# A change to a kernel

A Trainium2 kernel in raw Bass. Each change is traced through the code before it is run; then its result is given, and at the end why.

## The inputs

From the reference program:

~~~python
D_MODEL = 1024
BATCH = 1
SEQ = 256
DEPTH = 2
MEM_LEN = 256
MLA_HEADS = 8
MLA_NOPE = 64
MLA_ROPE = 32
MLA_V = 64
Q_LORA = 384
KV_LORA = 256
ROPE_THETA = 10000.0
Q_BLOCK = 128
HG_HEADS = 4
HG_KDIM = 128
HG_VDIM = 128
HG_CHUNK = 64
MEM_HEADS = 4
MEM_HDIM = 128
D_FF = 2816
N_BRANCH = 3
NORM_EPS = 1e-6
MLA_QK = MLA_NOPE + MLA_ROPE
HG_K = HG_HEADS * HG_KDIM
HG_V = HG_HEADS * HG_VDIM
MEM_W = MEM_HEADS * MEM_HDIM
IN_SPLITS = (Q_LORA, KV_LORA, MLA_ROPE, HG_K, HG_K, HG_V, HG_V, MEM_W, N_BRANCH * D_MODEL)
D_IN = sum(IN_SPLITS)
PLE_DIM = 256
NEG_INF = -1e30
NUM_BUCKETS = 32
MAX_DISTANCE = 128
A_HEADS = 4
A_HEAD_DIM = 64
A_QBLOCK = 128
B_HEADS = 8
B_GROUPS = 2
B_REP = B_HEADS // B_GROUPS
B_HEAD_DIM = 64
B_CMP_LEN = 32
B_CMP_STRIDE = 16
B_CMP_HIDDEN = 256
B_SEL_BLOCK = 64
B_SEL_TOPK = 16
B_WINDOW = 512
B_QBLOCK = 64
B_SEL_FORCE = 1e6
C_HEADS = 8
C_GROUPS = 2
C_REP = C_HEADS // C_GROUPS
C_HEAD_DIM = 64
C_WINDOW = 128
C_QBLOCK = 128
def setup_inputs(seed=0):
    out = dict(first_inputs(seed))
    for name, value in second_inputs(seed + 1).items():
        if name != "x":
            out[name + "_2"] = value
    return out
def setup_inputs(seed=0):
    import zlib
    import numpy as np
    out = dict(_drawn_inputs(seed))
    spreads = {}
    factors = {'ffn1_norm': 4.054,
     'mix_norm': 3.247,
     'q_lat_norm': 8.0,
     'kv_lat_norm': 8.0,
     'hg_out_norm': 6.089,
     'mem_norm': 8.0,
     'ffn2_norm': 4.488,
     'diff_subln_2': 2.749,
     'nsa_cmp_pos_2': 2.927,
     'swa_sinks_2': 8.0}
    for name, (base, spread) in spreads.items():
        noise = np.random.default_rng([zlib.crc32(name.encode()), seed]).standard_normal(out[name].shape)
        drawn = base * np.exp(spread * noise) if base else spread * noise
        out[name] = jnp.asarray(drawn.astype(out[name].dtype))
    for name, factor in factors.items():
        out[name] = (out[name] * factor).astype(out[name].dtype)
    return out
~~~

## The kernel

This version passes the check below. Parts that the changes do not touch are left out, as marked.

~~~python
import numpy as np
import concourse.bass as bass
from concourse import mybir
from concourse.alu_op_type import AluOpType as ALU
from contextlib import ExitStack
REGION_WORDS = 26420
FP = mybir.dt.float32
FR = mybir.dt.float32r
I32 = mybir.dt.int32
ACT = mybir.ActivationFunctionType
AX = mybir.AxisListType
P = 128
T = 256
NT = T // P
D = 1024
DK = D // P
FF = 2816
FK = FF // P
DEPTH = 2
# ... lines 20 to 24 left out
HG_H, CHUNK = 4, 64
# ... lines 26 to 29 left out
BUCKETS, BIAS_H = 32, 20
LAM_INIT = [0.8 - 0.6 * float(np.exp(-0.3 * l)) for l in range(DEPTH)]
TURN = (6.28125, 0.001934051513671875, 2.0 * float(np.pi) - 6.28125 - 0.001934051513671875)
NORMED_1 = DEPTH * (DK + 3 + 2 + 1) + DK
# ... lines 34 to 39 stand in the diff
PLACES = len(BASE) + len(OVERLAYS)
PARTS = (8, 8, 6)
C_Q, C_KV, C_KR, C_HQ, C_HF, C_HI, C_HG, C_MQ, C_GATE = 0, 384, 640, 672, 1184, 1696, 2208, 2720, 3232
# ... lines 43 to 49 left out
    def add(self, name, k=1):
        before = self.n.get(name, 0)
        self.n[name] = before + k
        return before
def constants():
# ... lines 55 to 75 left out
    freq = np.zeros((P, 1), np.float32)
# ... lines 77 to 82 left out
    half = BUCKETS // 2
# ... lines 84 to 94 left out
    mask_rows = np.zeros((P, BIAS_H), np.float32)
# ... lines 96 to 134 left out
        self.slab_first = {}
# ... lines 136 to 138 left out
        self.before = []
        self.after = []
# ... lines 141 to 159 left out
    def slab(self, last, dmas=1, split=False, words=SLOT, places=BASE):
        s = len(self.slab_last)
        place = min(places, key=self.free_at)
        before = self.latest[place]
# ... lines 164 to 212 left out
def make_plan():
    pl = Plan()
    def ffn(name, places, mixed=False):
        pl.slabs(name + ".in", [2], split=True, places=places)
        pl.products(name + ".norm", 1)
        pl.slabs(name + ".in", [2] * (FK - 1), split=True, places=places)
        for q in range(DK // 2):
            for t, kt in enumerate(PARTS):
                over = places[len(BASE):] if mixed and q == DK // 2 - 1 and t >= len(PARTS) - len(places) + len(BASE) else places
                pl.slabs(name + ".out", [2 if t == len(PARTS) - 1 else 0], split=True, words=kt * 256, places=over)
                if t < len(PARTS) - 1:
                    pl.part_read(len(pl.slab_last) - 1)
    def attention(name, kind, places=BASE):
        _, _, f, _, n = attention_numbers(pl.total, kind)
        pl.slab_first[name] = len(pl.slab_last)
# ... lines 228 to 231 left out
        L = f"1.{l}."
# ... lines 233 to 266 left out
        L = f"2.{l}."
# ... lines 268 to 296 left out
def build(nc, w, vec_places, out, scratch_rows):
    pl = make_plan()
    first, slab_first = pl.first, pl.slab_first
    cst = constant_places()
    n_cst, n_vec = w["cst"].shape[1], w["vec"].shape[1]
# ... lines 302 to 304 left out
    with ctx:
        def sb(name, shape, dt=FP):
            return ctx.enter_context(nc.sbuf_tensor(name, shape, dt))
        def sem(name):
            return ctx.enter_context(nc.semaphore(name))
        cst_sb = sb("cst_sb", [P, n_cst])
        vec_sb = sb("vec_sb", [P, n_vec])
        X = sb("X", [P, DK, T])
        U = sb("U", [P, DK, T])
# ... lines 314 to 320 left out
        V = sb("V", [P, T])
        RSTD = sb("RSTD", [P, T])
        COS = sb("COS", [P, T])
        SIN = sb("SIN", [P, T])
        SILU = sb("SILU", [P, 2, T])
        TMP = sb("TMP", [P, 2, 512])
        LB = sb("LB", [P, 6, HG_H])
        LAM = sb("LAM", [P, 6, DEPTH])
        TAB = sb("TAB", [P, BIAS_H])
        MX = sb("MX", [P, 2, 3, 2])
        SUM = sb("SUM", [P, 2, 3, 2])
        region_base = (nc.sbuf_base + 31) // 32 * 32
        REGION = sb("REGION", [P, REGION_WORDS])
# ... lines 334 to 354 left out
        ACC, SQX = U[:, DK - 1, :], U[:, DK - 2, :]
# ... lines 356 to 360 left out
        S = region(3, 2, 2, 260)
# ... lines 362 to 374 left out
        HQ, HGT, VH = region(HG_H, T), region(HG_H, T), region(NT, 512)
# ... lines 376 to 380 left out
        AT = region(HG_H, 3, P)
        RESET = REGION[:, used[0] - HG_H * 3 * P:used[0] - HG_H * 3 * P + HG_H * T]
# ... lines 383 to 395 left out
        WIN = region(BIAS_H, T)
# ... lines 397 to 399 left out
        ROWS = sb("ROWS", [P, 512])
        product_done = sem("product_done")
# ... lines 402 to 408 stand in the diff
        scratch_out = sem("scratch_out")
        result_out = sem("result_out")
# ... lines 411 to 417 stand in the diff
        u_full = sem("u_full")
        u_high = sem("u_high")
# ... lines 420 to 439 left out
        result_ready = sem("result_ready")
# ... lines 441 to 446 left out
        def con(name, n, rows=slice(0, P)):
            return cst_sb[rows, cst[name]:cst[name] + n]
        def vec(name, n, rows=slice(0, P)):
            return vec_sb[rows, vec_places[name]:vec_places[name] + n]
# ... lines 451 to 484 left out
            def to(self, s):
                while self.q < len(pl.splits) and pl.splits[self.q] <= s:
                    self.emit(pl.splits[self.q])
                    self.q += 1
        def wide(a, shape):
# ... lines 490 to 499 stand in the diff
                    if before in pl.part:
                        sp.wait_ge(part_read, pl.part[before])
                    else:
                        wait_product(sp, pl.slab_last[before])
                if pl.after[s] is not None:
                    wait_product(sp, pl.after[s])
            def load(s, *pairs):
                room(s)
                for dst, src in pairs:
                    sp.dma_start(dst, src).then_inc(weights_in[pl.place[s]], 16)
            def rows(a):
                return a.rearrange("(k p) n -> p k n", p=P)
# ... lines 512 to 517 stand in the diff
                for q in range(DK // 2):
                    k0 = 0
                    for kt in PARTS:
                        load(s, (slot(s, kt, 256), rows(wo[k0 * P:(k0 + kt) * P, q * 256:(q + 1) * 256])))
                        k0 += kt
                        s += 1
# ... lines 524 to 532 left out
            for l, L in enumerate(block1):
                ffn(L + "ffn1", w["w_ffn1_in"][l], w["w_ffn1_out"][l])
# ... lines 535 to 553 left out
            for l, L in enumerate(block2):
                ffn(L + "ffn1", w["ffn1_wi_2"][l], w["ffn1_wo_2"][l])
                wi = w["w_in_2"][l]
                for i, (kind, c, n, _) in enumerate(WIN2):
# ... lines 558 to 571 left out
                    if i in CMP_AFTER:
                        j = CMP_AFTER[i]
                        s = slab_first[L + f"cmp{j}"]
                        load(s, (slot(s, DK, 256), rows(w["nsa_cmp_w1_2"][l, j // 2][j % 2 * D:(j % 2 + 1) * D, :])))
# ... lines 576 to 579 left out
                gate = [wi[:, D_GATE + b * D:D_GATE + (b + 1) * D] for b in range(3)]
# ... lines 581 to 589 left out
                quarters(L + "wout", w["w_out_2"][l])
                ffn(L + "ffn2", w["ffn2_wi_2"][l], w["ffn2_wo_2"][l])
# ... lines 592 to 600 stand in the diff
                wait_product(pool, first[L + f"pairs{LEVELS}"])
                pool.dma_start(HX, w["memT"].rearrange("(k p) t -> p k t", p=P)).then_inc(mem_in, 16)
                if l == 0:
                    wait_evicted(pool, first["bias"])
                    _, _, f, _, _ = attention_numbers(first[L + "mla"], "mla")
                    for i in range(BIAS_WRITES):
                        wait_product(pool, f[i * len(f) // BIAS_WRITES])
                        n = P // BIAS_WRITES
                        pool.dma_start(scratch_rows[i * n:(i + 1) * n].rearrange("r h i -> h r i"),
                                       ROWS[0:BIAS_H, :].unsqueeze(1).broadcast_to([BIAS_H, n, 2 * T])).then_inc(scratch_out, 16)
            pool.wait_ge(scratch_out, 16 * BIAS_WRITES)
            for i in range(BIAS_READS):
                wait_product(pool, first["1.final.norm"] + 1 + 8 * i)
                n = BIAS_H // BIAS_READS
                wins = bass.AP(tensor=scratch_rows.tensor, offset=P - 1 + i * n * 2 * T,
                               ap=[[BIAS_H * 2 * T - 1, P], [2 * T, n], [1, T]])
# ... lines 617 to 621 left out
        def _(pe):
# ... lines 623 to 626 left out
            def product(n, groups, after=None):
                wait_room(pe, n)
                for o, terms in groups:
                    for i, (a, b) in enumerate(terms):
                        last = nc.tensor.matmul(o, a, b, start=i == 0, stop=i == len(terms) - 1)
                last.then_inc(product_done, 1)
# ... lines 633 to 641 left out
            def product_first(n, s, groups):
# ... lines 643 to 645 left out
                for j, (o, (wh, wl), cols) in enumerate(groups):
                    for i, (a, b) in enumerate(((wh, UH), (wl, UH), (wh, UL))):
                        if j == 0 and i == 1:
                            wait_split(pe, s)
                        for k in range(DK):
                            if j == 0 and i != 1:
                                pe.wait_ge(u_high if i == 0 else u_low, u + k + 1)
                            last = nc.tensor.matmul(o, a[:, k, cols], b[:, k, :], start=i == 0 and k == 0, stop=i == 2 and k == DK - 1)
                last.then_inc(product_done, 1)
            def u_parts():
                pe.wait_ge(u_low, tally.add("u", DK) + DK)
            def norm(n, squares, kt):
                pe.wait_ge(squares_ready, tally.add("squares_ready") + 1)
                tally.add("normed", kt)
                product(n, [(bank(n, 0, T), [(ones, squares[:, k, :]) for k in range(kt)])])
            def norm_x(n, tiles=DK):
                pe.wait_ge(squares_ready, tally.add("squares_ready") + 1)
                tally.add("normed", tiles)
                product(n, [(bank(n, 0, T), [(ones, ACC)])])
            def ffn(name):
# ... lines 666 to 668 left out
                for j in range(FK):
# ... lines 670 to 675 left out
                    for side in range(2):
# ... lines 677 to 679 left out
                        for i, (a, b) in enumerate(((wh, UH), (wl, UH), (wh, UL))):
                            if opening and i == 1:
                                wait_split(pe, s)
                            for k in range(DK):
                                if opening and i != 1:
                                    pe.wait_ge(u_high if i == 0 else u_low, u + k + 1)
                                last = nc.tensor.matmul(bank(n, 0, T), a[:, k, side * P:(side + 1) * P], b[:, k, :],
# ... lines 687 to 692 stand in the diff
                    n = first[name + ".out"] + 2 * q
                    k0 = 0
                    for t, kt in enumerate(PARTS):
                        wh, wl = parts(s, kt, 256)
                        wait_split(pe, s)
                        for side in range(2):
                            if t == 0:
                                wait_room(pe, n + side)
                            for k in range(kt):
                                if q == side == 0:
                                    pe.wait_ge(hidden_low, hidden + k0 + k + 1)
                                for a, b in ((wh, HH), (wl, HH), (wh, HL)):
                                    last = nc.tensor.matmul(bank(n + side, 0, T), a[:, k, side * P:(side + 1) * P], b[:, k0 + k, :],
                                                            start=k0 + k == 0 and a is wh and b is HH, stop=k0 + k == FK - 1 and b is HL)
                            if t == len(PARTS) - 1:
                                last.then_inc(product_done, 1)
                        if t < len(PARTS) - 1:
                            last.then_inc(part_read, 1)
# ... lines 711 to 722 left out
            def quarters(name, act, count=4):
                for i in range(count):
                    s = slab_first[name] + i
                    (wait_split if act is UP else wait_weights)(pe, s)
# ... lines 727 to 733 left out
            def attention(name, kind, scores, values):
# ... lines 735 to 737 left out
                for i in range(-2, units):
                    if i >= 0:
                        pe.wait_ge(probs_ready, base + i + 1)
                        qt, par = i % 2, i % 2
                        for b in range(n_t):
# ... lines 743 to 751 left out
                            for src, dst in gr:
                                last = nc.tensor.transpose(dst, src, ident)
                            last.then_inc(product_done, 1)
# ... lines 755 to 763 left out
                    if 0 <= i + 1 < units:
                        for j in range(DK // units):
# ... lines 766 to 768 left out
                            product(f[i + 1] + j, [(bank(f[i + 1] + j, 0, T),
                                                    [(slot(sl, DK, 256)[:, k, m % 2 * P:(m % 2 + 1) * P], U[:, k, :]) for k in range(DK)])])
                    if i >= 0:
# ... lines 772 to 774 left out
                        for rows, c, terms in values(i):
                            for j, (v, b, c0, kn) in enumerate(terms):
# ... lines 777 to 783 stand in the diff
                def pairs(level):
                    pe.wait_ge(pair_ready, l * (LEVELS + 1) + level + 1)
# ... lines 786 to 789 left out
                    for tt in ((0, 1) if level < LEVELS else (0,)):
                        n = first[L + f"pairs{level}"] + tt
                        q = slice(tt * P, tt * P + P) if level < LEVELS else slice(P, 2 * P)
                        product(n, [(bank(n, h * P, h * P + P), [(left[:, h, tt * P:tt * P + P], right[:, h, q])])
                                    for h in range(HG_H)])
                for i, (c, width, count) in enumerate(WIN1):
                    n, s = first[L + f"win{i}"], slab_first[L + f"win{i}"]
                    if c == C_KR:
                        wait_weights(pe, s)
                        product(n, [(bank(n)[64:96, 0:T], [(slot(s, DK, width)[:, k, :], U[:, k, :]) for k in range(DK)])])
# ... lines 800 to 815 left out
                if l == 0:
                    pe.wait_ge(setup_done, 1)
# ... lines 818 to 847 left out
                for i in range(2):
                    n = first[L + "hg.o"] + i
                    wait_room(pe, n)
                    for g in range(2):
                        h = 2 * i + g
                        nc.tensor.matmul(bank(n, g * T, g * T + T), VH[:, 0, h * P:h * P + P], AT[:, h, 0:2, :], start=True, stop=False)
                        last = nc.tensor.matmul(bank(n, g * T + P, g * T + T), VH[:, 1, h * P:h * P + P], AT[:, h, 2, :], start=False, stop=True)
                    last.then_inc(product_done, 1)
                quarters(L + "hg.gate0", UP, 2)
                pe.wait_ge(squares_ready, tally.add("squares_ready") + 1)
# ... lines 858 to 900 left out
            for l, L in enumerate(block2):
# ... lines 902 to 957 left out
                pe.wait_ge(squares_ready, tally.add("squares_ready") + 1)
# ... lines 959 to 1004 left out
        def _(act):
            tally = Tally()
            def link(ins):
                ins.then_inc(act_step, 1)
                act.wait_ge(act_step, tally.add("act_step") + 1)
            def half_tanh(n, dst, src):
                wait_product(act, n)
                nc.scalar.activation(dst, src, ACT.Tanh, scale=0.5).then_inc(evicted[n % BANKS], 1)
# ... lines 1013 to 1015 left out
            def norm(v=V, r=RSTD):
                act.wait_ge(mean_ready, tally.add("mean_ready") + 1)
                link(nc.scalar.activation(r, v, ACT.Ln))
                nc.scalar.activation(r, r, ACT.Exp, scale=-0.5).then_inc(rstd_ready, 1)
            def norm_x(n):
                wait_product(act, n)
                nc.scalar.activation(RSTD[:], bank(n, 0, T), ACT.Ln, bias=con("eps", 1), scale=1.0 / D).then_inc(evicted[n % BANKS], 1)
                wait_evicted(act, n)
                nc.scalar.activation(RSTD[:], RSTD[:], ACT.Exp, scale=-0.5).then_inc(rstd_ready, 1)
# ... lines 1025 to 1027 left out
            def split_high(m, gain):
                nc.scalar.activation(UH[:, m, :], X[:, m, :], ACT.Copy, scale=gain[:, m:m + 1]).then_inc(u_high, 1)
            feed = Feed(feed_high)
            def norm_u(n, s):
                feed.to(s)
                norm_x(n)
                full = tally.add("u_full", DK)
                for k in range(DK):
# ... lines 1036 to 1042 stand in the diff
                    for i in (2 * j, 2 * j + 1):
                        act.wait_ge(hidden_full, hidden + i + 1)
                        nc.scalar.activation(HH[:, i, :], HF[:, i % 2, :], ACT.Copy).then_inc(hidden_high, 1)
                feed.to(s0 + 1)
                for j in range(FK // 2):
                    n = p0 + 4 * j + (j > 0)
                    feed.to(s0 + 2 * j + 2)
                    if j == 0:
                        norm_x(first[name + ".norm"])
                    for side in range(2):
                        wait_evicted(act, n + side)
                        nc.scalar.activation(SILU[:, side, :], SILU[:, side, :], ACT.Silu).then_inc(gate_done, 1)
                    feed.to(s0 + 2 * j + 3)
                    hidden_parts(j)
                s = slab_first[name + ".out"]
                for q in range(DK // 2):
                    for t in range(len(PARTS)):
                        if q < DK // 2 - 1 or t == 0:
# ... lines 1061 to 1066 stand in the diff
                            split_high(m, gain)
            def attention(name, kind, scale=1.0, merged=None):
                units, n_s, n_t, n_b = ATTN[kind]
# ... lines 1070 to 1075 left out
                for i in range(units + 1):
                    if i < units:
                        qt = par = i % 2
                        act.wait_ge(max_ready, base + i + 1)
                        for b in range(n_b):
# ... lines 1081 to 1083 left out
                            for g in range(2):
                                src = bank(s[i])[:, g * T:(g + 1) * T] if kind == "mem" else S[:, b, par, g, 0:nk]
                                last = nc.scalar.activation(S[:, b, par, g, 0:nk], src, ACT.Exp, bias=MX[:, par, b, g:g + 1],
                                                            scale=scale, accum_out=SUM[:, par, b, g:g + 1])
                        last.then_inc(evicted[s[i] % BANKS] if kind == "mem" else exp_done, 1)
                    if i >= 1:
# ... lines 1090 to 1092 left out
                        for b in range(n_t):
                            cmp = kind == "B" and b == 0
                            keys = 1 if cmp else NT if kind == "mem" else u % 2 + 1
                            c = (1 if kind == "A" else 2) * keys * P
                            rows = slice(0, blocks(u % 2)) if cmp else slice(0, P)
                            evict(t[u] + b, PT[rows, b, u % 2, 0:c], bank(t[u] + b)[rows, 0:c])
# ... lines 1099 to 1113 stand in the diff
                        feed.to(following)
                    if m == 4:
# ... lines 1116 to 1128 stand in the diff
                    feed.to(slab_first[L + f"win{i}"] + 1)
                    if i == 4:
                        act.wait_ge(hg_vec, tally.add("hg_vec") + 1)
                        link(nc.scalar.activation(HB, HA, ACT.Exp, scale=-1.0))
                        nc.scalar.activation(HB, HB, ACT.Ln, bias=1.0).then_inc(hg_act, 1)
                    if i == 5:
                        act.wait_ge(hg_vec, tally.add("hg_vec") + 1)
                        if l == 0:
                            nc.scalar.activation(HK, HK, ACT.Exp).then_inc(hg_act, 1)
                        else:
                            for h in range(HG_H):
                                k = HK[:, h * T:(h + 1) * T]
                                last = nc.scalar.activation(k, k, ACT.Exp, bias=LB[:, 4, h:h + 1])
                            last.then_inc(hg_act, 1)
                            act.wait_ge(hg_vec, tally.add("hg_vec") + 1)
                            link(nc.scalar.activation(HB, HA, ACT.Exp, scale=-1.0))
                            nc.scalar.activation(HB, HB, ACT.Ln, bias=1.0).then_inc(hg_act, 1)
                    if i >= PAIRS_AFTER:
                        level = i - PAIRS_AFTER
                        act.wait_ge(hg_vec, tally.add("hg_vec") + 1)
                        nc.scalar.activation(HX[:, level % 2, :], HX[:, level % 2, :], ACT.Exp).then_inc(hg_act, 1)
# ... lines 1150 to 1206 left out
            for l, L in enumerate(block2):
                ffn(L + "ffn1", slab_first[L + "win0"])
                norm_u(first[L + "mix.norm"], slab_first[L + "win0"])
                for i, (kind, c, width, count) in enumerate(WIN2):
# ... lines 1211 to 1217 left out
                                tile = (c - c0) // (64 if kind == "pairs" else P)
# ... lines 1219 to 1242 left out
                    if i in GELU_AFTER:
                        act.wait_ge(gelu_vec, tally.add("gelu_vec") + 1)
                        nc.scalar.activation(GY, GY, ACT.Exp, scale=-2.0 * (2.0 / np.pi) ** 0.5).then_inc(gelu_act, 1)
# ... lines 1246 to 1269 left out
        def _(dve):
            tally = Tally()
            v_ = nc.vector
            def link(ins):
                ins.then_inc(vec_step, 1)
                dve.wait_ge(vec_step, tally.add("vec_step") + 1)
# ... lines 1276 to 1280 left out
            def add_squares(m):
                if m == 0:
                    link(v_.tensor_tensor(ACC, X[:, 0, :], X[:, 0, :], ALU.mult))
                    return
                link(v_.tensor_tensor(SQX, X[:, m, :], X[:, m, :], ALU.mult))
                added = v_.tensor_tensor(ACC, ACC, SQX, ALU.add)
                if m < DK - 1:
                    link(added)
                else:
                    added.then_inc(squares_ready, 1)
            def add_to_x(name, factor, m):
                n = first[name] + m
                wait_product(dve, n)
                v_.scalar_tensor_tensor(X[:, m, :], bank(n, 0, T), factor, X[:, m, :], ALU.mult, ALU.add)\
                  .then_inc(evicted[n % BANKS], 1)
                wait_evicted(dve, n)
                add_squares(m)
            def take_low(s):
                dve.wait_ge(weights_high, pl.split[s] + 1)
                v_.tensor_tensor(split_ap(s, part_low(s)), raw_ap(s), split_ap(s, part_high(s)).bitcast(FP), ALU.subtract)\
                  .then_inc(weights_low, 1)
            feed = Feed(take_low)
            def norm_u(gain, s):
                u = tally.add("u_high", DK)
                norm_x(gain, U, done=u_full)
                feed.to(s)
                for k in range(DK):
                    dve.wait_ge(u_high, u + k + 1)
                    v_.tensor_tensor(UL[:, k, :], U[:, k, :], UH[:, k, :].bitcast(FP), ALU.subtract).then_inc(u_low, 1)
                feed.to(s + 1)
            def split_low(m, gain):
# ... lines 1312 to 1318 stand in the diff
                    wait_product(dve, n)
                    v_.tensor_tensor(dst, bank(n, 0, T), RSTD[:], ALU.mult).then_inc(evicted[n % BANKS], 1)
                def hidden_parts(j):
                    for i in (2 * j, 2 * j + 1):
                        dve.wait_ge(hidden_high, hidden + i + 1)
                        v_.tensor_tensor(HL[:, i, :], HF[:, i % 2, :], HH[:, i, :].bitcast(FP), ALU.subtract).then_inc(hidden_low, 1)
                feed.to(s0 + 1)
                for j in range(FK // 2):
                    n = p0 + 4 * j + (j > 0)
                    feed.to(s0 + 2 * j + 2)
                    if j == 0:
                        dve.wait_ge(rstd_ready, tally.add("rstd_ready") + 1)
                    for side in range(2):
                        scaled(SILU[:, side, :], n + side)
                    if j > 0:
                        hidden_parts(j - 1)
                    n = p0 + 4 * j + 3
                    scaled(TMP[:, 0, 0:T], n)
                    feed.to(s0 + 2 * j + 3)
                    scaled(TMP[:, 1, 0:T], n + 1)
                    for side in range(2):
                        i = 2 * j + side
                        wait_evicted(dve, n + side)
                        dve.wait_ge(gate_done, hidden + i + 1)
                        if i >= 2:
                            dve.wait_ge(hidden_low, hidden + i - 1)
                        v_.tensor_tensor(HF[:, side, :], SILU[:, side, :], TMP[:, side, 0:T], ALU.mult).then_inc(hidden_full, 1)
                hidden_parts(FK // 2 - 1)
                s = slab_first[name + ".out"]
                for q in range(DK // 2):
                    for t in range(len(PARTS)):
                        if q < DK // 2 - 1 or t == 0:
# ... lines 1351 to 1356 stand in the diff
                            split_low(m, gain)
            def project_out(name, gain, following):
                for m in range(DK):
# ... lines 1360 to 1364 left out
                    split_low(m, gain)
            def merge(name, start=False, end=False):
                for m in range(DK):
# ... lines 1368 to 1372 left out
                    else:
                        v_.scalar_tensor_tensor(TMP[:, m % 2, 0:T], g, 1.0, bank(n, 0, T), ALU.add, ALU.mult).then_inc(evicted[n % BANKS], 1)
                        wait_evicted(dve, n)
                        link(v_.tensor_tensor(MRG[:, m, :], MRG[:, m, :], TMP[:, m % 2, 0:T], ALU.add))
# ... lines 1377 to 1381 left out
            def attention(name, kind, scale, window=None, lam=None, sinks=None):
# ... lines 1383 to 1417 left out
                def scale_probs(i):
# ... lines 1419 to 1435 left out
                    for b in range(n_b):
                        nk = blocks(qt) if kind == "B" and b == 0 else T if kind == "mem" else (qt + 1) * P
                        for g in range(2):
                            p = S[:, b, par, g, 0:nk]
                            last = v_.tensor_scalar(p, p, SUM[:, par, b, g:g + 1], None, ALU.mult)
                    last.then_inc(probs_ready, 1)
# ... lines 1442 to 1458 left out
            def group_norm(name, squares, count, slabs=()):
                v_.tensor_tensor(squares, OT, OT, ALU.mult).then_inc(squares_ready, 1)
                for s in slabs[:1]:
                    feed.to(s)
                for i in range(2):
                    n = first[name] + i
                    wait_product(dve, n)
                    v_.tensor_scalar(TMP[:, i, :], bank(n), 1.0 / count, EPS, ALU.mult, ALU.add)\
                      .then_inc(evicted[n % BANKS], 1)
                    wait_evicted(dve, n)
                v_.tensor_copy(TMP[:, 0, 0:1], TMP[:, 0, 0:1]).then_inc(mean_ready, 1)
# ... lines 1470 to 1479 stand in the diff
                    link(v_.tensor_scalar(n, n, -12582912.0, None, ALU.add))
                    link(v_.scalar_tensor_tensor(r, n, -TURN[0], a, ALU.mult, ALU.add))
# ... lines 1482 to 1517 stand in the diff
                HA, HB = HX[:, 0, :], HX[:, 1, :]
                if l > 0:
                    link(v_.memset(RESET, 1.0))
                    link(v_.memset(RESET.rearrange("p (c t) -> p c t", t=CHUNK)[:, :, 0:1], 0.0))
                for i in range(4):
                    feed.to(win0 + i + 1)
# ... lines 1524 to 1526 left out
                feed.to(win0 + 5)
                dve.wait_ge(hg_act, tally.add("hg_act") + 1)
                link(v_.scalar_tensor_tensor(GS, Z, 0.0, HB, ALU.min, ALU.subtract))
                v_.tensor_tensor(HK, GS, Z, ALU.subtract).then_inc(hg_vec, 1)
                feed.to(win0 + 6)
                dve.wait_ge(hg_act, tally.add("hg_act") + 1)
                g = GS
                if l > 0:
                    for h in range(HG_H):
                        c = slice(h * T, (h + 1) * T)
# ... lines 1537 to 1546 left out
                v_.tensor_tensor_scan(GC, RESET, src, 0.0, ALU.mult, ALU.add).then_inc(pair_ready, 1)
                dve.wait_ge(pair_ready, l * (LEVELS + 1) + 1)
                def exponents(level):
                    x = HX[:, level % 2, :]
                    if level < 6:
# ... lines 1552 to 1556 left out
                        v_.tensor_tensor(xv[:, :, 0, :], pivot, gv[:, :, 0, :], ALU.subtract).then_inc(hg_vec, 1)
# ... lines 1558 to 1562 left out
                    if level == 6:
# ... lines 1564 to 1566 left out
                        v_.tensor_tensor(xv[:, :, 2, :], end(2), gv[:, :, 2, :], ALU.subtract).then_inc(hg_vec, 1)
# ... lines 1568 to 1596 left out
                def mean_square(n, count):
                    wait_product(dve, n)
                    v_.tensor_scalar(V[:], bank(n, 0, T), 1.0 / count, EPS, ALU.mult, ALU.add).then_inc(evicted[n % BANKS], 1)
                    wait_evicted(dve, n)
                    v_.tensor_copy(V[:, 0:1], V[:, 0:1]).then_inc(mean_ready, 1)
# ... lines 1602 to 1606 left out
                for level in range(LEVELS + 1):
                    if level < LEVELS:
                        feed.to(win0 + PAIRS_AFTER + level + 1)
                        if level >= 2:
                            wait_product(dve, first[L + f"pairs{level - 1}"] + 1)
                        exponents(level)
                    if level == LATENTS_AFTER - PAIRS_AFTER:
# ... lines 1614 to 1616 left out
                        v_.tensor_tensor(LATENT_SQ[:, 0:3, :], CQ, CQ, ALU.mult).then_inc(squares_ready, 1)
                        v_.tensor_tensor(LATENT_SQ[:, 3:5, :], CKV, CKV, ALU.mult).then_inc(squares_ready, 1)
# ... lines 1619 to 1625 left out
                wait_evicted(dve, first[L + f"pairs{LEVELS}"])
# ... lines 1627 to 1644 left out
                v_.tensor_tensor(TMP[64:96, 0, 0:T], bank(n)[64:96, 0:T], SIN[64:96, :], ALU.mult).then_inc(evicted[n % BANKS], 1)
# ... lines 1646 to 1659 left out
                v_.tensor_tensor(MEM_SQ, MEM, MEM, ALU.mult).then_inc(squares_ready, 1)
# ... lines 1661 to 1681 left out
            for l, L in enumerate(block2):
                ffn(L + "ffn1", slab_first[L + "win0"])
                norm_u(vec(f"norm_g{l}1", DK), slab_first[L + "win0"])
                win0 = slab_first[L + "win0"]
                feed.to(win0 + 1)
                for kv in range(2):
# ... lines 1688 to 1692 left out
                    for half in range(2):
                        dst = (BLK, BLK2)[kv][:, 8 * half:8 * half + 8, :].rearrange("p l (g n) -> p l g n", g=2)
                        tok = src[:, :, 16 * half:16 * half + 240].rearrange("p g (n l two) -> p l g n two", l=8, two=2)[:, :, :, :, 0]
                        pos = vec(f"pos{l}{kv}", 16)[:, 8 * half:8 * half + 8].unsqueeze(2).unsqueeze(3).broadcast_to([P, 8, 2, 15])
                        last = v_.tensor_tensor(dst, tok, pos, ALU.add)
                    last.then_inc(blocks_ready, 1)
# ... lines 1699 to 1738 left out
                v_.tensor_tensor(OT, OT, TMP[:].rearrange("p a (b t) -> p (a b) t", t=T), ALU.mult).then_inc(normed, 1)
# ... lines 1740 to 1748 left out
                for m in range(DK):
# ... lines 1750 to 1753 left out
                    v_.tensor_tensor(X[:, m, :], X[:, m, :], GATE[:, m, :], ALU.add).then_inc(ple_added, 1)
# ... lines 1755 to 1782 left out
~~~

## The check

Each version is built for the chip and then run in the instruction-level simulator with its race detector on. The run must end, and the outputs must be finite and agree with the reference within bounds. A version can fail by a data race, a semaphore race, a deadlock, NaN or inf, wrong values, a read of memory that it has not written, or a refusal by the build. The simulator fills memory that was never written with NaN and refuses most reads of bytes that still belong to an earlier tile. The race detector takes semaphore waits and drains, with what follows from them, as order. Queue order serves between TensorE's matmuls and transposes, except in the row-tile case below; on another engine it does not order a compute instruction's write after an earlier compute instruction's read, whatever the distance. It also counts as data races, when nothing orders them, two engines on one PSUM bank and 32-partition quadrant, reads included; two matmuls from different row tiles of one tiling mode into one bank and quadrant; and two Pool instructions in which different Q7 cores both read or both write the same 16 partitions, the cores being counted from each operand's start partition. A wait on an engine's compute instruction covers its earlier compute instructions. Most reads of SBUF or PSUM bytes last written under another tensor's name are refused, padding included.

## Change 1, to the kernel above

~~~diff
--- before.py
+++ after.py
@@ -34,6 +34,7 @@
 BANKS = 8
 BIAS_WRITES, BIAS_READS = 8, 4
 SLOT = 2048
+GAINS = 8
 BASE = (0, 1, 2)
 OVERLAYS = {3: 11312, 4: 15408, 5: 19504, 6: 0, 7: 4096}
 FEED_1, FEED_2, MIX, SIDE, ENDS = BASE + (3, 4, 5), BASE + (3, 4), BASE + (6, 7), BASE + (3,), BASE + (3, 5)
@@ -402,7 +403,10 @@
         evicted = [sem(f"evicted{b}") for b in range(BANKS)]
         weights_in = [sem(f"weights_in{i}") for i in range(PLACES)]
         inputs_in = sem("inputs_in")
+        constants_read = sem("constants_read")
+        gains_in = sem("gains_in")
         x_in = sem("x_in")
+        x_squared = sem("x_squared")
         mem_in = sem("mem_in")
         layer_in = sem("layer_in")
         windows_in = sem("windows_in")
@@ -411,7 +415,6 @@
         setup_done = sem("setup_done")
         angle_ready = sem("angle_ready")
         rope_ready = sem("rope_ready")
-        lambda_ready = sem("lambda_ready")
         squares_ready = sem("squares_ready")
         weights_high = sem("weights_high")
         weights_low = sem("weights_low")
@@ -490,10 +493,14 @@
             return a.broadcast_to(shape)
         @block.sync
         def _(sp):
-            sp.dma_start(COS[64:96, :].bitcast(I32), w["pos"]).then_inc(inputs_in, 16)
-            sp.dma_start(cst_sb[:], w["cst"]).then_inc(inputs_in, 16)
-            sp.dma_start(vec_sb[:], w["vec"]).then_inc(inputs_in, 16)
-            sp.dma_start(X[:], w["xT"].rearrange("(k p) t -> p k t", p=P)).then_inc(x_in, 16)
+            sp.dma_start(vec_sb[:, 0:GAINS], w["vec"][:, 0:GAINS]).then_inc(gains_in, 16)
+            for i in range(2):
+                half = w["xT"][i * D // 2:(i + 1) * D // 2].rearrange("(k p) t -> p k t", p=P)
+                sp.dma_start(X[:, i * DK // 2:(i + 1) * DK // 2, :], half).then_inc(x_in, 16)
+            def constants_in():
+                sp.dma_start(cst_sb[:], w["cst"]).then_inc(constants_read, 16)
+                sp.dma_start(COS[64:96, :].bitcast(I32), w["pos"]).then_inc(inputs_in, 16)
+                sp.dma_start(vec_sb[:, GAINS:n_vec], w["vec"][:, GAINS:n_vec]).then_inc(inputs_in, 16)
             def room(s):
                 before = pl.before[s]
                 if before is not None:
@@ -512,6 +519,8 @@
             def ffn(name, wi, wo):
                 s = slab_first[name + ".in"]
                 for j in range(FK):
+                    if s + j == 2:
+                        constants_in()
                     c = j // 2 * 256 + j % 2 * FF
                     load(s + j, (slot(s + j, DK, 256), rows(wi[:, c:c + 256])))
                 s = slab_first[name + ".out"]
@@ -592,9 +601,10 @@
                 s = slab_first[L + "ple.p"]
                 load(s, (slot(s, 2, D), rows(w["w_ple_2"][l])))
                 quarters(L + "ple.gate", w["w_ple_gate_2"][l])
-            sp.wait_ge(result_ready, DK)
-            sp.dma_start(out.rearrange("(k p) t -> p k t", p=P), U[:]).then_inc(result_out, 16)
-            sp.wait_ge(result_out, 16)
+            for k in range(0, DK, 2):
+                sp.wait_ge(result_ready, k + 2)
+                sp.dma_start(out[k * P:(k + 2) * P].rearrange("(k p) t -> p k t", p=P), U[:, k:k + 2, :]).then_inc(result_out, 16)
+            sp.wait_ge(result_out, 16 * DK // 2)
         @block.gpsimd
         def _(pool):
             for l, L in enumerate(block1):
@@ -687,6 +697,7 @@
                                                         start=i == 0 and k == 0, stop=i == 2 and k == DK - 1)
                         last.then_inc(product_done, 1)
                     if j == 0:
+                        pe.wait_ge(constants_read, 16)
                         norm_x(first[name + ".norm"], 0)
                 s = slab_first[name + ".out"]
                 for q in range(DK // 2):
@@ -777,7 +788,6 @@
                                 last = nc.tensor.matmul(bank(o[i])[rows, c:c + P], v, PT[0:kn, b, par, c0:c0 + P],
                                                         start=j == 0, stop=j == len(terms) - 1)
                         last.then_inc(product_done, 1)
-            pe.wait_ge(inputs_in, 48)
             for l, L in enumerate(block1):
                 ffn(L + "ffn1")
                 norm_x(first[L + "mix.norm"], 0)
@@ -1036,7 +1046,7 @@
                     act.wait_ge(u_full, full + k + 1)
                     nc.scalar.activation(UH[:, k, :], U[:, k, :], ACT.Copy).then_inc(u_high, 1)
                 feed.to(s + 1)
-            def ffn(name, then, gain=None):
+            def ffn(name, then, gain=None, setup=None):
                 s0, p0 = slab_first[name + ".in"], first[name + ".in"]
                 hidden = tally.add("hidden", FK)
                 def hidden_parts(j):
@@ -1061,6 +1071,8 @@
                             feed.to(s + len(PARTS) * q + t + 2)
                     if q == DK // 2 - 1 and then is not None:
                         feed.to(then)
+                    if setup is not None:
+                        setup(q)
                     if gain is not None:
                         for m in (2 * q, 2 * q + 1):
                             wait_evicted(act, first[name + ".out"] + m)
@@ -1099,15 +1111,16 @@
                     if i < units:
                         for j in range(n_f):
                             half_tanh(f[i] + j, GATE[:, i * n_f + j, :], bank(f[i] + j, 0, T))
-            def tables():
-                act.wait_ge(angle_ready, 1)
-                nc.scalar.activation(SIN[64:96, :], SIN[64:96, :], ACT.Sin)
-                nc.scalar.activation(COS[64:96, :], COS[64:96, :], ACT.Sin).then_inc(rope_ready, 1)
-                act.wait_ge(angle_ready, 2)
-                link(nc.scalar.activation(LB[:, 2, :], LB[:, 1, :], ACT.Exp, scale=-1.0))
-                nc.scalar.activation(LB[:, 2, :], LB[:, 2, :], ACT.Ln, bias=1.0).then_inc(rope_ready, 1)
-                act.wait_ge(angle_ready, 3)
-                nc.scalar.activation(LAM[:, 2:4, :], LAM[:, 0:2, :], ACT.Exp).then_inc(lambda_ready, 1)
+            def tables(q):
+                if q == 1:
+                    act.wait_ge(angle_ready, 1)
+                    nc.scalar.activation(SIN[64:96, :], SIN[64:96, :], ACT.Sin)
+                    nc.scalar.activation(COS[64:96, :], COS[64:96, :], ACT.Sin).then_inc(rope_ready, 1)
+                if q == 2:
+                    act.wait_ge(angle_ready, 2)
+                    link(nc.scalar.activation(LB[:, 2, :], LB[:, 1, :], ACT.Exp, scale=-1.0))
+                    nc.scalar.activation(LAM[:, 2:4, :], LAM[:, 0:2, :], ACT.Exp)
+                    nc.scalar.activation(LB[:, 2, :], LB[:, 2, :], ACT.Ln, bias=1.0).then_inc(rope_ready, 1)
             def project_out(name, gain, following):
                 for m in range(DK):
                     if m == 2:
@@ -1116,13 +1129,14 @@
                         feed.to(following + 1)
                     wait_evicted(act, first[name] + m)
                     split_high(m, gain)
-            act.wait_ge(inputs_in, 48)
-            act.wait_ge(x_in, 16)
+            act.wait_ge(gains_in, 16)
             for m in range(DK):
+                act.wait_ge(x_in, 16 * (m * 2 // DK + 1))
                 split_high(m, vec("ffn1_norm0", DK))
-            tables()
+            feed.to(slab_first["1.0.ffn1.in"])
+            nc.scalar.activation(U[:], X[:], ACT.Square).then_inc(x_squared, 1)
             for l, L in enumerate(block1):
-                ffn(L + "ffn1", slab_first[L + "win0"])
+                ffn(L + "ffn1", slab_first[L + "win0"], setup=tables if l == 0 else None)
                 norm_u(first[L + "mix.norm"], slab_first[L + "win0"])
                 HA, HB = HX[:, 0, :], HX[:, 1, :]
                 for i, (c, width, count) in enumerate(WIN1):
@@ -1312,7 +1326,7 @@
                 dve.wait_ge(u_high, tally.add("u_high") + 1)
                 v_.scalar_tensor_tensor(UL[:, m, :], X[:, m, :], gain[:, m:m + 1], UH[:, m, :].bitcast(FP), ALU.mult, ALU.subtract)\
                   .then_inc(u_low, 1)
-            def ffn(name, then, gain=None):
+            def ffn(name, then, gain=None, setup=None):
                 s0, p0 = slab_first[name + ".in"], first[name + ".in"]
                 hidden = tally.add("hidden", FK)
                 def scaled(dst, n):
@@ -1351,6 +1365,8 @@
                             feed.to(s + len(PARTS) * q + t + 2)
                     if q == DK // 2 - 1 and then is not None:
                         feed.to(then)
+                    if setup is not None:
+                        setup(q)
                     for m in (2 * q, 2 * q + 1):
                         add_to_x(name + ".out", 0.5, m)
                         if gain is not None:
@@ -1470,10 +1486,13 @@
                 for s in slabs[1:]:
                     feed.to(s)
                 dve.wait_ge(rstd_ready, tally.add("rstd_ready") + 1)
-            def tables():
-                link(v_.tensor_copy(V[64:96, :], COS[64:96, :].bitcast(I32)))
-                link(v_.tensor_scalar(V[64:96, :], V[64:96, :], con("freq", 1, slice(64, 96)), None, ALU.mult))
-                for table, turn in ((SIN, 0.0), (COS, 0.25)):
+            def tables(q):
+                if q == 0:
+                    dve.wait_ge(inputs_in, 32)
+                    link(v_.tensor_copy(V[64:96, :], COS[64:96, :].bitcast(I32)))
+                    link(v_.tensor_scalar(V[64:96, :], V[64:96, :], con("freq", 1, slice(64, 96)), None, ALU.mult))
+                if q < 2:
+                    table, turn = ((SIN, 0.0), (COS, 0.25))[q]
                     a, n, r = V[64:96, :], TMP[64:96, 0, T:2 * T], table[64:96, :]
                     link(v_.tensor_scalar(n, a, 1.0 / (2.0 * np.pi), turn, ALU.mult, ALU.add))
                     link(v_.tensor_scalar(n, n, 12582912.0, None, ALU.add))
@@ -1482,36 +1501,43 @@
                     link(v_.scalar_tensor_tensor(r, n, -TURN[1], r, ALU.mult, ALU.add))
                     link(v_.scalar_tensor_tensor(r, n, -TURN[2], r, ALU.mult, ALU.add))
                     link(v_.tensor_scalar(r, r, turn * 2.0 * np.pi, None, ALU.add))
-                    link(v_.tensor_scalar(r, r, 3.1415925, -3.1415925, ALU.min, ALU.max))
-                v_.memset(RESET, 1.0).then_inc(angle_ready, 1)
-                link(v_.tensor_tensor(LB[:, 0, :], vec("lb1", HG_H), vec("lb0", HG_H), ALU.subtract))
-                v_.scalar_tensor_tensor(LB[:, 1, :], LB[:, 0, :], -1.0, LB[:, 0, :], ALU.mult, ALU.max).then_inc(angle_ready, 1)
-                dve.wait_ge(rope_ready, 2)
-                link(v_.scalar_tensor_tensor(LB[:, 3, :], LB[:, 0, :], 0.0, LB[:, 2, :], ALU.min, ALU.subtract))
-                link(v_.tensor_tensor(LB[:, 4, :], LB[:, 3, :], LB[:, 0, :], ALU.subtract))
-                link(v_.tensor_tensor(LB[:, 5, :], LB[:, 4, :], LB[:, 3, :], ALU.subtract))
-                for l in range(DEPTH):
-                    pairs = vec(f"lambda{l}", 256).rearrange("p (a b d) -> p a b d", a=2, b=2)
-                    prod = TMP[:, l, 0:P].rearrange("p (a d) -> p a d", a=2)
-                    link(v_.tensor_tensor(prod, pairs[:, :, 0, :], pairs[:, :, 1, :], ALU.mult))
-                    link(v_.reduce_sum(LAM[:, 0:2, l], prod, AX.X))
-                v_.memset(RESET.rearrange("p (c t) -> p c t", t=CHUNK)[:, :, 0:1], 0.0).then_inc(angle_ready, 1)
-                dve.wait_ge(lambda_ready, 1)
-                link(v_.tensor_tensor(LAM[:, 4, :], LAM[:, 3, :], LAM[:, 2, :], ALU.subtract))
-                for l in range(DEPTH):
-                    link(v_.tensor_scalar(LAM[:, 5, l:l + 1], LAM[:, 4, l:l + 1], -LAM_INIT[l], None, ALU.add))
-                v_.tensor_copy(TAB[0:BUCKETS, :], vec("rel_bias", BIAS_H, slice(0, BUCKETS)))
-                v_.tensor_copy(TAB[BUCKETS:BUCKETS + 2, :], con("mask_rows", BIAS_H, slice(BUCKETS, BUCKETS + 2))).then_inc(setup_done, 1)
-            dve.wait_ge(inputs_in, 48)
-            tables()
-            dve.wait_ge(x_in, 16)
-            for m in range(DK):
-                add_squares(m)
+                    last = v_.tensor_scalar(r, r, 3.1415925, -3.1415925, ALU.min, ALU.max)
+                    if q == 0:
+                        link(last)
+                    else:
+                        last.then_inc(angle_ready, 1)
+                if q == 2:
+                    v_.memset(RESET, 1.0)
+                    link(v_.tensor_tensor(LB[:, 0, :], vec("lb1", HG_H), vec("lb0", HG_H), ALU.subtract))
+                    link(v_.scalar_tensor_tensor(LB[:, 1, :], LB[:, 0, :], -1.0, LB[:, 0, :], ALU.mult, ALU.max))
+                    for l in range(DEPTH):
+                        pairs = vec(f"lambda{l}", 256).rearrange("p (a b d) -> p a b d", a=2, b=2)
+                        prod = TMP[:, l, 0:P].rearrange("p (a d) -> p a d", a=2)
+                        link(v_.tensor_tensor(prod, pairs[:, :, 0, :], pairs[:, :, 1, :], ALU.mult))
+                        link(v_.reduce_sum(LAM[:, 0:2, l], prod, AX.X))
+                    v_.memset(RESET.rearrange("p (c t) -> p c t", t=CHUNK)[:, :, 0:1], 0.0).then_inc(angle_ready, 1)
+                if q == 3:
+                    dve.wait_ge(rope_ready, 2)
+                    link(v_.scalar_tensor_tensor(LB[:, 3, :], LB[:, 0, :], 0.0, LB[:, 2, :], ALU.min, ALU.subtract))
+                    link(v_.tensor_tensor(LB[:, 4, :], LB[:, 3, :], LB[:, 0, :], ALU.subtract))
+                    link(v_.tensor_tensor(LB[:, 5, :], LB[:, 4, :], LB[:, 3, :], ALU.subtract))
+                    link(v_.tensor_tensor(LAM[:, 4, :], LAM[:, 3, :], LAM[:, 2, :], ALU.subtract))
+                    for l in range(DEPTH):
+                        link(v_.tensor_scalar(LAM[:, 5, l:l + 1], LAM[:, 4, l:l + 1], -LAM_INIT[l], None, ALU.add))
+                    v_.tensor_copy(TAB[0:BUCKETS, :], vec("rel_bias", BIAS_H, slice(0, BUCKETS)))
+                    v_.tensor_copy(TAB[BUCKETS:BUCKETS + 2, :], con("mask_rows", BIAS_H, slice(BUCKETS, BUCKETS + 2))).then_inc(setup_done, 1)
+            dve.wait_ge(x_in, 32)
+            dve.wait_ge(gains_in, 16)
             for m in range(DK):
                 split_low(m, vec("ffn1_norm0", DK))
+            feed.to(slab_first["1.0.ffn1.in"])
+            dve.wait_ge(x_squared, 1)
+            link(v_.tensor_tensor(U[:, 4:8, :], U[:, 4:8, :], U[:, 0:4, :], ALU.add))
+            link(v_.tensor_tensor(U[:, 6:8, :], U[:, 6:8, :], U[:, 4:6, :], ALU.add))
+            v_.tensor_tensor(ACC, ACC, SQX, ALU.add).then_inc(squares_ready, 1)
             heads = "p (h t) -> p h t"
             for l, L in enumerate(block1):
-                ffn(L + "ffn1", slab_first[L + "win0"])
+                ffn(L + "ffn1", slab_first[L + "win0"], setup=tables if l == 0 else None)
                 norm_u(vec(f"mix_norm{l}", DK), slab_first[L + "win0"])
                 win0 = slab_first[L + "win0"]
                 feed.to(win0 + 1)
~~~

### Trace

1. The diff, hunk by hunk.
   - Constants: `GAINS = 8`.
   - Semaphores: adds `constants_read`, `gains_in` and `x_squared`; removes `lambda_ready`.
   - SP start: columns 0:8 of `vec_sb` on `gains_in`; `X` in two DMAs on `x_in`; `constants_in()` holds the `cst_sb`, `COS` and remaining `vec_sb` loads.
   - SP `ffn`: calls `constants_in()` before slab 2.
   - SP end: four stores of `U`, two tiles each, on `result_out`.
   - PE: waits `constants_read` before the norm product; drops `inputs_in` 48.
   - ACT `ffn`: `setup(q)` hook.
   - ACT `tables(q)`: Sin at q=1; LB and LAM work at q=2.
   - ACT prologue: waits `gains_in`, then `x_in` per tile; slab 0 feed; one Square of `X` into `U`.
   - DVE `ffn`: same hook.
   - DVE `tables(q)`: the old setup spread over q=0..3.
   - DVE prologue: waits `x_in` 32, splits, then a tree sum in `U`.

2. `GAINS`. The prologue reads `vec("ffn1_norm0", DK)`, eight columns. They are covered by `gains_in` only if that name sits at column 0 of `vec_places`. The dictionary is built outside the printed lines. The constant equals DK, so the width fits, and the place is not decided here.

3. The `X` loads. For i=0: `w["xT"][0:512]` goes to `X[:, 0:4, :]`. For i=1: rows 512:1024 go to `X[:, 4:8, :]`. Shapes are [128, 4, 256] on both sides. Both carry `.then_inc(x_in, 16)`, and SP issues the second with no wait between them. Both are in flight together on one semaphore.

4. The ACT wait is `act.wait_ge(x_in, 16 * (m * 2 // DK + 1))`. For m=0, 0//8=0, so the threshold is 16. For m=3, 6//8=0, again 16. For m=4, 8//8=1, giving 32. For m=7, 14//8=1, giving 32. Thus tiles 0..3 are read behind a threshold of 16 on a semaphore that can collect 32.
   Can 16 be reached without the whole first half? The outermost dimension of each transfer is 128 partitions, so k=16 engines each add 1 per DMA. The Trainium skill's DMA page states that engines finish independently, and that with two DMAs in flight on one semaphore the wait for an earlier one can pass on increments of the later one. Example: fifteen engines have finished DMA 0, and one of those has also finished DMA 1. The count is 16, while the sixteenth engine's share of DMA 0 has not landed.

5. Does anything else order the first half before `split_high(0, ...)`? It reads `X[:, m, :]` into `UH`. The only preceding waits are `gains_in` 16, which concerns another DMA, and `x_in` 16. Sharing the SP queue does not help: the same page says completion is not FIFO per issuing engine. The wait is therefore ambiguous, on every schedule, because no wait separates the two issues. The same ambiguity leaves the read of `X` unordered, but it stems from the semaphore wait.

6. Other shared semaphores. `inputs_in` now has two DMAs, and DVE waits 32, the full total. `result_out` has four stores; SP waits `16 * DK // 2` = 64, the full total. `constants_read` and `gains_in` have one DMA each, waited at 16. DVE's `x_in` wait is 32, full. Only the ACT wait at 16 is partial.

7. Constants. `s + j == 2` holds once, in 1.0.ffn1, whose first slab is 0. PE waits `constants_read` 16 before `norm_x`, which uses `ones`. ACT's `con("eps", 1)` comes after `wait_product` on that norm product, so it follows. DVE's `con("freq", ...)` at q=0 comes after its `rstd_ready` wait in `ffn`, which follows from the same product. `mask_rows` is later still. These reads are ordered without a direct wait.

8. Square and sum. ACT writes `U[0:8]` and increments `x_squared`; DVE waits 1. Then `U[4:8] += U[0:4]`, linked; `U[6:8] += U[4:6]`, linked; `ACC` (tile 7) += `SQX` (tile 6). Tile 7 becomes 7+3+5+1 and tile 6 becomes 6+2+4+0, so the sum is all eight. Before Square, ACT has waited `x_in` 32 at m=4. `UL` is written by DVE, under another name. The sum is right.

9. Could the setup deadlock? At q=1, ACT waits `angle_ready` 1, which DVE's last clamp at q=1 gives. At q=2, ACT waits 2, given by the final memset of `RESET`. At q=3, DVE waits `rope_ready` 2: the Sin group gives 1 and the LB Ln gives 2, both by ACT's q=2. Both engines feed slabs before `setup(q)`, and DVE's feed needs only ACT's feeds at the same q, issued before ACT's setup. No cycle.

10. Setup data. `SIN` is built at q=0 and `COS` at q=1, after the integer positions were copied to `V`. The scratch is `TMP[64:96, 0, T:2*T]`, while the FFN uses columns 0:T. Lambda products use `TMP[:, l, 0:P]` at q=2, after DVE's last hidden product. `LAM[:, 0:2]` is linked before `angle_ready` reaches 2. ACT's LAM Exp stands before the LB Ln whose increment makes `rope_ready` 2, and a wait on an engine's compute instruction covers its earlier compute instructions, so dropping `lambda_ready` loses no order.

11. `RESET` is now written at q=2 of an FFN whose weights may occupy overlays 3 to 5. Its address depends on `used[0]` and on region lines left out, so overlap with a live slab is not decidable. It would come much later than step 5 in any case.

12. Stores. The wait is `result_ready` k+2 for tiles k and k+1: 2, 4, 6, 8. The producers are left out; if they increment in tile order on one engine, each wait covers its pair.

13. Ranking. The partial wait on `x_in` is in the prologue, met before any FFN work, and is independent of schedule: increments of either `X` DMA can satisfy the threshold of 16. The unread addresses in steps 2 and 11 are only possible faults, and `RESET` comes later. The expected report is a semaphore race at ACT's `x_in` wait, with the race on `X[:, 0:4, :]` as its close alternative.

Verdict before the run: it fails with a semaphore race (chance of passing: 8 in 100).

### Result

The version failed with a semaphore race.

~~~text
SemaphoreRace: Activation (I-22539) waits for semaphore $120 x_in >= 16, which can be met by SP (I-73) (incremented it to 16) and also by SP (I-74) (incremented it to 32): on hardware the wait may pass after either.
~~~

## Trying a fix

Step 4 found this. I-73 and I-74 are SP's two `X` loads, and I-22539 is ACT's wait for `x_in` at 16, which either load can help to meet. Each half needs its own semaphore, waited at its full 16, which also keeps the early start.

~~~diff
--- before.py
+++ after.py
@@ -406,5 +406,5 @@
         constants_read = sem("constants_read")
         gains_in = sem("gains_in")
-        x_in = sem("x_in")
+        x_in = [sem(f"x_in{i}") for i in range(2)]
         x_squared = sem("x_squared")
         mem_in = sem("mem_in")
@@ -497,5 +497,5 @@
             for i in range(2):
                 half = w["xT"][i * D // 2:(i + 1) * D // 2].rearrange("(k p) t -> p k t", p=P)
-                sp.dma_start(X[:, i * DK // 2:(i + 1) * DK // 2, :], half).then_inc(x_in, 16)
+                sp.dma_start(X[:, i * DK // 2:(i + 1) * DK // 2, :], half).then_inc(x_in[i], 16)
             def constants_in():
                 sp.dma_start(cst_sb[:], w["cst"]).then_inc(constants_read, 16)
@@ -1132,5 +1132,5 @@
             act.wait_ge(gains_in, 16)
             for m in range(DK):
-                act.wait_ge(x_in, 16 * (m * 2 // DK + 1))
+                act.wait_ge(x_in[m * 2 // DK], 16)
                 split_high(m, vec("ffn1_norm0", DK))
             feed.to(slab_first["1.0.ffn1.in"])
@@ -1527,5 +1527,6 @@
                     v_.tensor_copy(TAB[0:BUCKETS, :], vec("rel_bias", BIAS_H, slice(0, BUCKETS)))
                     v_.tensor_copy(TAB[BUCKETS:BUCKETS + 2, :], con("mask_rows", BIAS_H, slice(BUCKETS, BUCKETS + 2))).then_inc(setup_done, 1)
-            dve.wait_ge(x_in, 32)
+            for i in range(2):
+                dve.wait_ge(x_in[i], 16)
             dve.wait_ge(gains_in, 16)
             for m in range(DK):
~~~

Each semaphore now collects one DMA's 16, so no wait is ambiguous, and ACT and DVE still cover both halves. One more semaphore is needed than in the failing version. Left open are the place of `ffn1_norm0` in `vec_sb`, the producers of `result_ready`, and any fault in the moved setup that this race hid. `RESET` already survived this FFN before the change, so its overlap is unlikely. Chance of passing: 82 in 100.

The patched version passed the check.

The pass confirms that two semaphores, each waited at its full 16, end the ambiguity; the patched version was not run on a chip. The patch cures the fault and gives up no part of the change, since ACT still starts after the first half of `X`. The forecast's remark on `RESET` rests partly on left-out lines. No other printed wait needed mending, and the hunks were not tested singly.

## Why change 1 failed

The deciding rule is on the Trainium skill's DMA page: up to 16 SDMA engines finish independently, and two in-flight DMAs that share a semaphore can fill each other's count. The page reports stale reads of this kind on trn2, so on a chip ACT could read parts of `X` that have not landed; this version was not run on one. In the kernel before the change, one DMA loaded all of `X`, so 16 was its full count.

The trace in hindsight. Steps 3 to 5 decided it, and they hold.

Recounted: m = 3 gives 16, m = 4 gives 32, `result_out` totals 4 × 16 = 64, and the tree sum in step 8 holds all eight squares.

Steps 2 and 11 rested on left-out lines (`vec_places`, `used[0]`) and step 12 on unseen producers of `result_ready`; all three left the matter open. The patched version keeps those lines, so its pass shows that the check finds no fault there; the chip was not run.

To carry over. When one load is split into several DMAs so that a consumer can start early, check whether any wait asks for less than the total that the DMAs in flight can add to its semaphore. A partial threshold does not identify which transfer has landed.
